# A change to a kernel

A Trainium2 kernel in raw Bass for eight cores. Each change is traced through the code before it is run; then its result is given, and at the end why.

## The inputs

From the reference program:

~~~python
D_MODEL = 1024
BATCH = 8
SEQ = 2048
DEPTH = 4
GRID_W = 64
CTX_LEN = 256
N_MIXERS = 3
Q_BLOCK = 128
ROPE_THETA = 10000.0
LN_EPS = 1e-5
RMS_EPS = 1e-6
NEG_INF = -1e30
A_HEADS = 8
A_KV_HEADS = 2
A_HEAD_DIM = 128
B_HEADS = 16
B_KV_HEADS = 4
B_HEAD_DIM = 64
WINDOW = 128
C_HEADS = 8
C_HEAD_DIM = 64
N_GROUPS = 4
EXPERTS_PER_GROUP = 8
EXPERT_FF = 512
TOP_K = 2
N_A = (DEPTH + 2) // 3
N_B = (DEPTH + 1) // 3
N_C = DEPTH // 3
DEEPNORM_ALPHA = (2.0 * DEPTH) ** 0.25
DEEPNORM_BETA = (8.0 * DEPTH) ** -0.25
kernel_name = 'hybrid_diffusion_backbone'
def setup_inputs(seed: int = 0) -> dict:
    key = jax.random.key(seed)
    ks = iter(jax.random.split(key, 32))
    D = D_MODEL
    def nrm(shape, scale):
        return jax.random.normal(next(ks), shape, jnp.float32) * scale
    a_qkv = (A_HEADS + 2 * A_KV_HEADS) * A_HEAD_DIM
    b_qkv = (B_HEADS + 2 * B_KV_HEADS) * B_HEAD_DIM
    c_qkv = 3 * 2 * C_HEADS * C_HEAD_DIM
    n_exp = N_GROUPS * EXPERTS_PER_GROUP
    return {
        'x': nrm((BATCH, SEQ, D), 1.0),
        'c': nrm((BATCH, D), 1.0),
        'ctx': nrm((BATCH, CTX_LEN, D), 1.0),
        'c_ctx': nrm((D,), 1.0),
        'w_mod': nrm((DEPTH, D, 6 * D), 0.5 * D ** -0.5),
        'b_mod': nrm((DEPTH, 6 * D), 0.02),
        'ln_gain': 1.0 + nrm((DEPTH, 2, D), 0.02),
        'ln_bias': nrm((DEPTH, 2, D), 0.02),
        'a_w_qkv': nrm((N_A, D, a_qkv), D ** -0.5),
        'a_q_gain': 1.0 + nrm((N_A, A_HEAD_DIM), 0.02),
        'a_k_gain': 1.0 + nrm((N_A, A_HEAD_DIM), 0.02),
        'a_w_o': nrm((N_A, A_HEADS * A_HEAD_DIM, D), DEEPNORM_BETA * (A_HEADS * A_HEAD_DIM) ** -0.5),
        'b_w_qkv': nrm((N_B, D, b_qkv), D ** -0.5),
        'b_sink': nrm((N_B, B_HEADS), 0.5),
        'b_w_o': nrm((N_B, B_HEADS * B_HEAD_DIM, D), DEEPNORM_BETA * (B_HEADS * B_HEAD_DIM) ** -0.5),
        'c_w_qkv': nrm((N_C, D, c_qkv), D ** -0.5),
        'c_lam_q1': nrm((N_C, C_HEAD_DIM), 0.1),
        'c_lam_k1': nrm((N_C, C_HEAD_DIM), 0.1),
        'c_lam_q2': nrm((N_C, C_HEAD_DIM), 0.1),
        'c_lam_k2': nrm((N_C, C_HEAD_DIM), 0.1),
        'c_subln_gain': 1.0 + nrm((N_C, 2 * C_HEAD_DIM), 0.02),
        'c_w_o': nrm((N_C, 2 * C_HEADS * C_HEAD_DIM, D), DEEPNORM_BETA * (2 * C_HEADS * C_HEAD_DIM) ** -0.5),
        'moe_w_group': nrm((DEPTH, D, N_GROUPS), D ** -0.5),
        'moe_b_group': nrm((DEPTH, N_GROUPS), 0.01),
        'moe_w_expert': nrm((DEPTH, D, n_exp), D ** -0.5),
        'moe_b_expert': nrm((DEPTH, n_exp), 0.01),
        'moe_w_gate': nrm((DEPTH, N_GROUPS, EXPERTS_PER_GROUP, D, EXPERT_FF), D ** -0.5),
        'moe_w_up': nrm((DEPTH, N_GROUPS, EXPERTS_PER_GROUP, D, EXPERT_FF), D ** -0.5),
        'moe_w_down': nrm((DEPTH, N_GROUPS, EXPERTS_PER_GROUP, EXPERT_FF, D), DEEPNORM_BETA * EXPERT_FF ** -0.5),
    }
~~~

## The kernel

This version passes the check below. Parts that the changes do not touch are left out, as marked.

~~~python
import contextlib
import itertools
import math
import numpy as np
import concourse.bass as bass
import concourse.mybir as mybir
from concourse.bass_utils import run_bass_kernel_spmd
F32 = mybir.dt.float32
BF16 = mybir.dt.bfloat16
I32 = mybir.dt.int32
AF = mybir.ActivationFunctionType
ALU = mybir.AluOpType
AX = mybir.AxisListType
D = 1024
SEQ = 2048
NCTX = 256
NT = SEQ + NCTX
NTILE = NT // 128
DEPTH = 4
ALPHA = (2.0 * DEPTH) ** 0.25
LN_EPS = 1e-5
RMS_EPS = 1e-6
THETA = 10000.0
ST = [(0, 512), (512, 512), (1024, 512), (1536, 512), (2048, 256)]
DMA_RING = 8
RING_OF = {"conv": 6}
def ring_len(name):
    return RING_OF.get(name, DMA_RING)
MAXB = 67
WSLOT = 12288
NSLOT = 6
CONV_US = 8.5
class _Op:
    __slots__ = ("eng", "fn", "deps", "dma", "sig", "dsem", "dval", "idx", "bg", "ring", "reg")
    def __init__(self, eng, fn, deps, dma, idx, ring):
        self.ring = ring
        self.reg = None
        self.eng = eng
        self.fn = fn
        self.deps = deps
        self.dma = dma
        self.sig = 0
        self.dsem = None
        self.dval = 0
        self.idx = idx
        self.bg = False
class Prog:
    ENGS = ("pe", "act", "dve", "pool", "sp")
    def __init__(self, nc):
        self.nc = nc
        self.ops = []
        self.last_w = {}
        self.readers = {}
        self.dma_hist = {}
        self.last_on = {}
        self.bar = {}
        self.cur = None
    def add(self, eng, fn, r=(), w=(), dma=False, bg=False, ring=None):
        deps = set()
        for b in r:
# ... lines 61 to 72 left out
        ring = ring or eng
        op = _Op(eng, fn, deps, dma, idx, ring)
        op.bg = bg
# ... lines 76 to 90 left out
        return idx
    def barrier(self):
        s = set(self.last_on.values())
        for h in self.dma_hist.values():
            s |= {d for d in h[-DMA_RING:] if not self.ops[d].bg}
        for e in self.ENGS:
            self.bar[e] = set(s) | self.bar.get(e, set())
    def pe(self, fn, r=(), w=()):
        return self.add("pe", fn, r, w)
    def act(self, fn, r=(), w=()):
        return self.add("act", fn, r, w)
    def dve(self, fn, r=(), w=()):
        return self.add("dve", fn, r, w)
    def pool(self, fn, r=(), w=()):
        return self.add("pool", fn, r, w)
    def dma(self, eng, fn, r=(), w=(), bg=False, ring=None):
        return self.add(eng, fn, r, w, dma=True, bg=bg, ring=ring)
    def emit(self):
# ... lines 109 to 121 left out
        cnt = {e: 0 for e in self.ENGS}
# ... lines 123 to 139 left out
        with contextlib.ExitStack() as es:
            csem = {e: es.enter_context(nc.semaphore("s_" + e)) for e in self.ENGS}
            dsem = {}
            for e in dcount:
                for k in range(min(ring_len(e), dcount[e])):
                    dsem[(e, k)] = es.enter_context(nc.semaphore("d_%s_%d" % (e, k)))
            block = es.enter_context(nc.Block())
            by_eng = {e: [op for op in ops if op.eng == e] for e in self.ENGS}
            def run(engname, eng):
                waited = {}
                held = {}
                def waits(deps, known):
                    for d in sorted(deps):
                        dop = ops[d]
                        if dop.dma:
                            sem, val, key = dsem[dop.dsem], dop.dval, ("d",) + dop.dsem
                        else:
                            sem, val, key = csem[dop.eng], dop.sig, ("c", dop.eng)
                        if known.get(key, 0) >= val:
                            continue
                        known[key] = val
                        eng.wait_ge(sem, val)
                def one(op, known):
                    waits([d for d in op.deps if ops[d].dma or op.dma or not (ops[d].eng == "pe" and engname == "pe")], known)
                    ins = op.fn(eng)
                    if op.dma:
                        ins.then_inc(dsem[op.dsem], 16)
                    elif op.sig:
                        ins.then_inc(csem[engname], 1)
# ... lines 169 to 199 left out
                if engname == "sp":
                    for e in self.ENGS:
                        if cnt[e] > 0 and e != "sp":
                            eng.wait_ge(csem[e], cnt[e])
                    for e in dcount:
                        if e.startswith("gx"):
# ... lines 206 to 212 left out
            def _(eng):
                run("pe", eng)
            @block.scalar
            def _(eng):
                run("act", eng)
            @block.vector
            def _(eng):
                run("dve", eng)
            @block.gpsimd
            def _(eng):
                run("pool", eng)
            @block.sync
            def _(eng):
                run("sp", eng)
def _consts():
    ident = np.eye(128, dtype=np.float32)
    def rmat(hd):
        nf = hd // 4
        R = np.zeros((128, 128), np.float32)
        for b in range(0, 128, hd):
            for ax in range(2):
                o = b + ax * 2 * nf
                for f in range(nf):
                    R[o + f, o + nf + f] = -1.0
                    R[o + nf + f, o + f] = 1.0
        return np.ascontiguousarray(R.T)
# ... lines 239 to 241 left out
        row = (t // 64).astype(np.float32)
# ... lines 243 to 272 left out
INPUT_SHAPES = {
# ... lines 274 to 284 left out
def build_nc(n_layers=DEPTH):
    nc = bass.Bass("TRN2", target_bir_lowering=False)
    I = {k: nc.dram_tensor(k, v, F32, kind="ExternalInput").ap() for k, v in INPUT_SHAPES.items()}
    out = nc.dram_tensor("out", [SEQ, D], F32, kind="ExternalOutput").ap()
    xs = nc.dram_tensor("xs_scr", [NT, D], F32, kind="Internal").ap()
    md = nc.dram_tensor("md_scr", [4, 2, 6 * D], F32, kind="Internal").ap()
    hd_ = nc.dram_tensor("h_scr", [NT, D], BF16, kind="Internal").ap()
    ys = nc.dram_tensor("y_scr", [MAXB * 128, D], F32, kind="Internal").ap()
    wc = [nc.dram_tensor("wc_scr%d" % k, [32, 128, WSLOT], BF16, kind="Internal").ap() for k in range(n_layers)]
    base = [16512]
    def alloc(name, shape, dt, off=None):
        nbytes = int(np.prod(shape[1:])) * (2 if dt == BF16 else 4)
        if off is None:
            off = base[0]
            base[0] += (nbytes + 63) // 64 * 64
        return nc.alloc_sbuf_tensor_at(name, shape, dt, offset=off)
# ... lines 301 to 306 left out
    sT = alloc("sT", [128, 8, 2], F32)
    modT = alloc("modT", [128, 8, 8], F32)
    small = alloc("small", [128, 64], F32)
    esb = alloc("esb", [128, 16], F32)
    lnp = alloc("lnp", [128, 2, D], F32)
    gb = alloc("gb", [128, 2, D], F32)
# ... lines 313 to 317 left out
    wts = alloc("wts", [128, 2, NTILE], F32)
    lst = alloc("lst", [128, MAXB], I32)
    btab = alloc("btab", [1, 68, 4], I32)
    rscr = alloc("rscr", [128, 64], F32)
    onesF = alloc("onesF", [1, 128], F32)
    W0 = base[0]
    KB = 1024
# ... lines 325 to 335 left out
    WBASE = W0
# ... lines 337 to 339 left out
    hrow = alloc("hrow", [128, 2, D], F32, W0 + 84 * KB)
# ... lines 341 to 359 left out
    assert NSLOT * WSLOT * 2 <= 144 * KB
    ohr = alloc("ohr", [128, 2 * NTILE, 128], BF16, W0 + 120 * KB)
    ohq = alloc("ohq", [128, 2 * NTILE, MAXB], BF16, W0 + 120 * KB + 9216)
    ohx = alloc("ohx", [128, 2 * NTILE, 2, MAXB], BF16, W0 + 120 * KB + 9216 + 4864)
    S = [alloc("S%d" % i, [128, 512], F32, M0 + 18 * KB + 2 * KB * i) for i in range(4)]
    hTf = alloc("hTf", [128, 8, 128], F32, M0 + 18 * KB + 2 * KB * 3)
    Ball = alloc("Ball", [128, 6, 512], BF16, M0 + 26 * KB)
    Bs = [Ball[:, i, :] for i in range(6)]
    xt = [alloc("xt%d" % i, [128, D], F32, o) for i, o in enumerate((M0 + 32 * KB, M0 + 36 * KB, W0 + 48 * KB, W0 + 52 * KB))]
    end = M0 + 40 * KB
    assert end <= 229344, end
    wm = [alloc("wm%d" % i, [128, 8, 512], F32, W0 + 16 * KB * i) for i in range(2)]
    m_sb = alloc("m_sb", [2, 6 * D], F32, W0 + 32 * KB)
    bm = alloc("bm", [2, 6 * D], F32, W0 + 56 * KB)
    psall = nc.alloc_psum_tensor("psall", [128, 4096], F32)
    ps = [psall[:, i * 512:(i + 1) * 512] for i in range(8)]
    PS = ["ps%d" % i for i in range(8)]
    P = Prog(nc)
    P.dma("sp", lambda e: e.dma_start(out=identF[:], in_=I["k_ident"]), w=["identF"])
    P.dma("pool", lambda e: e.dma_start(out=rt128[:], in_=I["k_rt128"]), w=["rt128"])
    P.dma("pool", lambda e: e.dma_start(out=rt64[:], in_=I["k_rt64"]), w=["rt64"])
    P.dve(lambda e: e.memset(ones_bf[:], 1.0), w=["ones_bf"])
    P.dve(lambda e: e.memset(onesF[:], 1.0), w=["onesF"])
    P.dma("sp", lambda e: e.dma_start(out=aux[:], in_=I["k_aux"]), w=["aux"])
    P.dma("pool", lambda e: e.dma_start(out=ltri[:], in_=I["k_aux"][:, 128:256]), w=["ltri"])
    P.dma("pool", lambda e: e.dma_start(out=identB[:], in_=I["k_ident"]), w=["identB"])
    P.dma("sp", lambda e: e.dma_start(out=cT[:, :, 0], in_=I["c"].rearrange("(c p) -> p c", p=128)), w=["cT"])
    P.dma("sp", lambda e: e.dma_start(out=cT[:, :, 1], in_=I["c_ctx"].rearrange("(c p) -> p c", p=128)), w=["cT"])
    P.act(lambda e: e.activation(out=sT[:], in_=cT[:], func=AF.Silu), r=["cT"], w=["sT"])
    cnt = 0
    for i in range(n_layers):
        for r_ in range(2):
            P.dma("sp", lambda e, i=i, r_=r_: e.dma_start(out=bm[r_:r_ + 1, :], in_=I["b_mod"][i:i + 1, :]), w=["bm"])
        for j in range(12):
            s = cnt % 2
            cnt += 1
            P.dma("sp", lambda e, i=i, j=j, s=s: e.dma_start(
                out=wm[s][:], in_=I["w_mod"][i][:, j * 512:(j + 1) * 512].rearrange("(c p) n -> p c n", p=128)),
                w=["wm%d" % s])
            pb = ps[j % 2]
            for kc in range(8):
                P.pe(lambda e, s=s, kc=kc, pb=pb: e.matmul(pb[0:2, :], lhsT=sT[:, kc, :], rhs=wm[s][:, kc, :],
                                                           start=(kc == 0), stop=(kc == 7)),
                     r=["sT", "wm%d" % s], w=[PS[j % 2]])
            P.dve(lambda e, j=j, pb=pb: e.tensor_tensor(out=m_sb[0:2, j * 512:(j + 1) * 512], in0=pb[0:2, :],
                                                        in1=bm[0:2, j * 512:(j + 1) * 512], op=ALU.add),
                  r=[PS[j % 2], "bm"], w=["m_sb"])
        P.dma("sp", lambda e, i=i: e.dma_start(out=md[i], in_=m_sb[0:2, :]), r=["m_sb"], w=["md%d" % i])
    P.barrier()
    prol = [True]
    def bcast_row(dst_ap, src_row, name, r=()):
        P.dma("sp", lambda e: e.dma_start(out=dst_ap, in_=src_row.rearrange("(o n) -> o n", o=1).broadcast_to([128, src_row.shape[0]])), r=r, w=[name])
    def load_mod(i):
        for slot, (v, row) in enumerate([(0, 0), (1, 0), (0, 1), (1, 1)]):
            P.dma("sp", lambda e, slot=slot, v=v, row=row: e.dma_start(
                out=modT[:, slot, :], in_=md[i][row, v * D:(v + 1) * D].rearrange("(c p) -> p c", p=128)),
                r=["md%d" % i], w=["modT%d" % slot])
        for slot in (1, 3):
            P.dve(lambda e, slot=slot: e.tensor_scalar(out=modT[:, slot, :], in0=modT[:, slot, :], scalar1=1.0,
                                                       scalar2=None, op0=ALU.add), r=["modT%d" % slot], w=["modT%d" % slot])
    def load_gate(i, v):
        for row in range(2):
            bcast_row(gb[:, row, :], md[i][row, v * D:(v + 1) * D], "gb%d" % row, r=["md%d" % i])
    def load_ln(i, j):
        bcast_row(lnp[:, 0, :], I["ln_gain"][i, j, :], "lnp0")
        bcast_row(lnp[:, 1, :], I["ln_bias"][i, j, :], "lnp1")
    def ln_stats(t, src, nm_src):
        o, z = 32 * (t % 2), "_%d" % (t % 2)
        st6 = rscr[:, o:o + 12].rearrange("p (a b) -> p a b", a=2)
        for h in range(2):
            P.dve(lambda e, h=h: e.bn_stats(out=st6[:, h, :], in_=src[:, h * 512:(h + 1) * 512]), r=[nm_src], w=["st6" + z])
        P.dve(lambda e: e.bn_aggr(out=rscr[:, o + 12:o + 14], in_=rscr[:, o:o + 12]), r=["st6" + z], w=["mv" + z])
        P.act(lambda e: e.activation(out=rscr[:, o + 14:o + 15], in_=rscr[:, o + 13:o + 14], func=AF.Ln, bias=small[:, 0:1], scale=1.0),
              r=["mv" + z, "small"], w=["sd" + z])
        P.act(lambda e: e.activation(out=rscr[:, o + 15:o + 16], in_=rscr[:, o + 14:o + 15], func=AF.Exp, scale=-0.5), r=["sd" + z], w=["rstd" + z])
    def ln_apply(t, src, dst, nm_src, nm_dst):
        o, z = 32 * (t % 2), "_%d" % (t % 2)
        P.dve(lambda e: e.tensor_scalar(out=rscr[:, o + 16:o + 17], in0=rscr[:, o + 12:o + 13], scalar1=rscr[:, o + 15:o + 16], scalar2=-1.0,
                                        op0=ALU.mult, op1=ALU.mult), r=["mv" + z, "rstd" + z], w=["nb" + z])
        P.act(lambda e: e.activation(out=dst, in_=src, func=AF.Identity, scale=rscr[:, o + 15:o + 16], bias=rscr[:, o + 16:o + 17]),
              r=[nm_src, "rstd" + z, "nb" + z], w=[nm_dst])
        P.pool(lambda e: e.tensor_tensor(out=dst, in0=dst, in1=lnp[:, 0, :], op=ALU.mult), r=[nm_dst, "lnp0"], w=[nm_dst])
        P.pool(lambda e: e.tensor_tensor(out=dst, in0=dst, in1=lnp[:, 1, :], op=ALU.add), r=[nm_dst, "lnp1"], w=[nm_dst])
    def build_hT_tile(src, nm_src, t, sc_slot, sh_slot, pb2):
        for c in range(8):
            pb = ps[pb2 + c // 4]
            P.pe(lambda e, c=c, pb=pb: e.transpose(out=pb[:, (c % 4) * 128:(c % 4 + 1) * 128],
                                                   in_=src[:, c * 128:(c + 1) * 128], identity=identF[:]),
                 r=[nm_src, "identF"], w=[PS[pb2 + c // 4]])
        for c in range(8):
            pb = ps[pb2 + c // 4]
            pin = pb[:, (c % 4) * 128:(c % 4 + 1) * 128]
            dst = hT[:, c, t * 128:(t + 1) * 128]
            if c < 4:
                P.act(lambda e, pin=pin, dst=dst, c=c: e.activation(out=dst, in_=pin, func=AF.Identity,
                                                                    scale=modT[:, sc_slot, c:c + 1],
                                                                    bias=modT[:, sh_slot, c:c + 1]),
                      r=[PS[pb2 + c // 4], "modT%d" % sc_slot, "modT%d" % sh_slot], w=["hT_%d_0" % t])
            else:
                P.dve(lambda e, pin=pin, dst=dst, c=c: e.tensor_scalar(out=dst, in0=pin, scalar1=modT[:, sc_slot, c:c + 1],
                                                                       scalar2=modT[:, sh_slot, c:c + 1], op0=ALU.mult,
                                                                       op1=ALU.add),
                      r=[PS[pb2 + c // 4], "modT%d" % sc_slot, "modT%d" % sh_slot], w=["hT_%d_1" % t])
    def hT_names(t0, n):
        return ["hT_%d_%d" % (t, z) for t in range(t0 // 128, (t0 + n) // 128) for z in range(2)]
    def wsrc_of(i):
        return [I["moe_w_gate"][i].rearrange("g e (p c) n -> (g e) p (c n)", c=8),
                I["moe_w_up"][i].rearrange("g e (p c) n -> (g e) p (c n)", c=8),
                I["moe_w_down"][i].rearrange("g e (p c) n -> (g e) p (c n)", c=4)]
    KCOLS = {0: 1536, 1: 1536, 2: 3072}
    wq_s = [None] + [nc.dram_tensor("wq_scr%d" % k, [128, 8 * KCOLS[k % 3]], BF16, kind="Internal").ap() for k in range(1, n_layers)]
    wo_s = [None] + [nc.dram_tensor("wo_scr%d" % k, [128, 8 * D], BF16, kind="Internal").ap() for k in range(1, n_layers)]
    cvq = []
    for i_ in range(n_layers):
        if i_:
            wi = [I["a_w_qkv"], I["b_w_qkv"], I["c_w_qkv"]][i_ % 3][i_ // 3].rearrange("(c p) n -> p c n", p=128)
            wo_i = [I["a_w_o"], I["b_w_o"], I["c_w_o"]][i_ % 3][i_ // 3].rearrange("(c p) n -> p c n", p=128)
            nk = KCOLS[i_ % 3]
            for c in range(0, 8, 2):
                cvq.append((i_ - 1, wq_s[i_][:, c * nk:(c + 2) * nk].rearrange("p (c n) -> p c n", c=2), wi[:, c:c + 2, :], "wqs%d" % i_))
            for c in range(0, 8, 4):
                cvq.append((i_ - 1, wo_s[i_][:, c * D:(c + 4) * D].rearrange("p (c n) -> p c n", c=4), wo_i[:, c:c + 4, :], "wos%d" % i_))
        for ex in range(32):
            for q in range(3):
                cvq.append((i_, wc[i_][ex][:, q * 4096:(q + 1) * 4096], wsrc_of(i_)[q][ex], "wc_%d_%d" % (i_, ex)))
    cvt = [0.0]
    def conv_one():
        _, dst, src, nm = cvq.pop(0)
        P.dma("pool", lambda e: e.dma_start(out=dst, in_=src, **({"max_dma_last_dim": 4096} if nm[1] == "c" else {})), w=[nm + "_%d" % len(cvq)], bg=True, ring="conv")
        cvn.setdefault(nm, []).append(nm + "_%d" % len(cvq))
    cvn = {}
    def conv_time(i, us):
        cvt[0] += us
        while cvt[0] >= CONV_US:
            cvt[0] -= CONV_US
            conv_some(i, 1)
    def conv_some(i, k):
        for _ in range(k):
            if cvq and cvq[0][0] <= i + 1:
                conv_one()
    def conv_flush(i):
        while cvq and cvq[0][0] <= i:
            conv_one()
    nblk = [0]
    def gather_tile(t):
        k = t % 4
        for q in range(2):
            P.dma("pool", lambda e, q=q: e.indirect_dma_start(
                out=yg[:, k, q, :], out_offset=None, in_=ys,
                in_offset=bass.IndirectOffsetOnAxis(ap=dest[:, q, t:t + 1], axis=0)),
                r=["dest"] + ["ys_%d" % b for b in range(nblk[0])], w=["yg%d_%d" % (k, q)])
    def load_x1(t):
        P.dma("sp", lambda e: e.dma_start(out=cx[t % 5][:], in_=xs[t * 128:(t + 1) * 128, :]), r=["xs_%d" % t], w=["cx%d" % (t % 5)])
    def combine_tile(t):
        k = t % 4
        row = 0 if t < 16 else 1
        if t == 0:
            for u in range(3):
                gather_tile(u)
                load_x1(u)
        if t + 3 < comb_tiles[0]:
            gather_tile(t + 3)
            load_x1(t + 3)
        y0, y1 = yg[:, k, 0, :], yg[:, k, 1, :]
        n0, n1, xn = "yg%d_0" % k, "yg%d_1" % k, "cx%d" % (t % 5)
        P.dve(lambda e: e.tensor_scalar(out=y0, in0=y0, scalar1=wts[:, 0, t:t + 1], scalar2=None, op0=ALU.mult),
              r=[n0, "wts"], w=[n0])
        P.dve(lambda e: e.scalar_tensor_tensor(out=y0, in0=y1, scalar=wts[:, 1, t:t + 1], in1=y0, op0=ALU.mult, op1=ALU.add),
              r=[n0, n1, "wts"], w=[n0])
        P.dve(lambda e: e.tensor_tensor(out=y0, in0=y0, in1=gb[:, row, :], op=ALU.mult), r=[n0, "gb%d" % row], w=[n0])
        P.dve(lambda e: e.scalar_tensor_tensor(out=cx[t % 5][:], in0=cx[t % 5][:], scalar=ALPHA, in1=y0, op0=ALU.mult, op1=ALU.add),
              r=[n0, xn], w=[xn])
    comb_tiles = [0]
    P.dve(lambda e: e.memset(small[:, 0:1], LN_EPS), w=["small"])
    P.dve(lambda e: e.memset(small[:, 1:2], RMS_EPS), w=["small"])
    def layer(i):
# ... lines 536 to 546 left out
        scale = hd ** -0.5
# ... lines 548 to 554 left out
        def x_load(t):
            if i == 0:
                src_d = I["x"][t * 128:(t + 1) * 128, :] if t < 16 else I["ctx"][(t - 16) * 128:(t - 15) * 128, :]
            else:
                src_d = xs[t * 128:(t + 1) * 128, :]
            P.dma("sp", lambda e: e.dma_start(out=xt[t % 4][:], in_=src_d), r=["xs_%d" % t], w=["xt%d" % (t % 4)])
        def p1a_a(t):
            if i == 0:
                for u in ([0, 1, 2] if t == 0 else [t + 2]):
                    if u < NTILE:
                        x_load(u)
            else:
                combine_tile(t)
                ln_stats(t, cx[t % 5][:], "cx%d" % (t % 5))
        def p1a_n(t):
            s = t % 4
            if i > 0:
                ln_apply(t, cx[t % 5][:], xt[s][:], "cx%d" % (t % 5), "xt%d" % s)
                P.dma("sp", lambda e, s=s, t=t: e.dma_start(out=xs[t * 128:(t + 1) * 128, :], in_=xt[s][:]),
                      r=["xt%d" % s], w=["xs_%d" % t])
        def p1a_b(t):
            s = t % 4
            lat = t < 16
            build_hT_tile(xt[s][:], "xt%d" % s, t, 1 if lat else 3, 0 if lat else 2, 2 * (t % 2))
        lag = 1 if i == 0 else 2
        for t in range(NTILE + lag):
            if t < NTILE:
                p1a_a(t)
            if 1 <= t < NTILE + 1:
                p1a_n(t - 1)
            if t >= lag:
                p1a_b(t - lag)
        P.barrier()
        P.dma("sp", lambda e: e.dma_start(out=cosT[:], in_=tabd[0]), w=["cosT"])
        load_gate(i, 2)
        load_ln(i, 0)
        P.dma("sp", lambda e: e.dma_start(out=wr[:, :, 0:4], in_=I["moe_w_group"][i].rearrange("(c p) n -> p c n", p=128)), w=["wr0"])
        P.dma("sp", lambda e: e.dma_start(out=wr[:, :, 4:36], in_=I["moe_w_expert"][i].rearrange("(c p) n -> p c n", p=128)), w=["wr1"])
        bcast_row(brb[:, 0:4], I["moe_b_group"][i, :], "brb0")
        bcast_row(brb[:, 4:36], I["moe_b_expert"][i, :], "brb1")
        if i + 1 < n_layers:
            load_mod(i + 1)
        P.dma("sp", lambda e: e.dma_start(out=sinT[:], in_=tabd[1]), w=["sinT"])
# ... lines 598 to 600 left out
        elif kind == 1:
            bcast_row(esb[:], I["b_sink"][0, :], "esb")
            P.act(lambda e: e.activation(out=esb[:], in_=esb[:], func=AF.Exp), r=["esb"], w=["esb"])
            P.dma("pool", lambda e: e.dma_start(out=maskb[:], in_=I["k_mask"]), w=["maskb"])
        else:
            lam_init = 0.8 - 0.6 * math.exp(-0.3 * i)
# ... lines 607 to 625 left out
        def nS():
            sidx[0] = (sidx[0] + 1) % 4
            return S[sidx[0]], "S%d" % sidx[0]
        def nB():
            bidx[0] = (bidx[0] + 1) % 6
            return Bs[bidx[0]], "B%d" % bidx[0]
        wcnt = [0]
        def load_wchunk(cols_list):
            s = wcnt[0] % 4
            wcnt[0] += 1
            for (d0, s0, n) in cols_list:
                P.dma("sp" if i else "pool", lambda e, s=s, d0=d0, s0=s0, n=n: e.dma_start(
                    out=wring[s][:, :, d0:d0 + n], in_=wqkv[:, :, s0:s0 + n]), r=cvn.get("wqs%d" % i, []),
                    w=["wring%d%s" % (s, "b" if d0 else "")])
            return wring[s], "wring%d" % s
        pcnt = [0]
        def proj_fm(wt, wnm, dstT, dst_c, dst_nm, mode):
            for (t0, n) in ST:
# ... lines 644 to 687 left out
                else:
# ... lines 689 to 701 left out
                    else:
                        P.act(lambda e, pA=pA, n=n, dst=dst: e.activation(out=dst, in_=pA[:, 0:n], func=AF.Identity), r=[nA], w=[dnm])
        def names_fm(nm, c, t0, n):
            res = []
            for (a, b) in ST:
                if a < t0 + n and t0 < a + b:
                    res.append("%s_%d_%d" % (nm, c, a))
            return res
        def plan(g):
            if kind == 0:
                ch = [([(0, (4 * g + j) * 128, 128)], qT, 4 * g + j, "qT", "A_q") for j in range(4)]
                ch.append(([(0, 1024 + g * 128, 128)], kT, 0, "kT", "A_k"))
            elif kind == 1:
                ch = [([(0, (4 * g + j) * 128, 128)], qT, 4 * g + j, "qT", "rope") for j in range(4)]
                ch += [([(0, 1024 + (2 * g + j) * 64, 64), (64, 1024 + (2 * g + j) * 64, 64)], kT, j, "kT", "rope") for j in range(2)]
            else:
                ch = [([(0, (4 * g + j) * 128, 128)], qT, 4 * g + j, "qT", "rope") for j in range(4)]
                ch += [([(0, 1024 + (4 * g + j) * 128, 128)], kT, j, "kT", "rope") for j in range(4)]
            return ch
        vcols, vsrc0, vstep = ((128, 1280, 128), (128, 1280, 128), (512, 2048, 512))[kind]
        def load_wv(g):
            vsrc = vsrc0 + g * vstep
            P.dma("sp" if i else "pool", lambda e: e.dma_start(
                out=wv[:, :, 0:vcols], in_=wqkv[:, :, vsrc:vsrc + vcols]), r=cvn.get("wqs%d" % i, []), w=["wv"])
        ahead = [load_wchunk(c[0]) for c in plan(0)[0:3]]
        for g in range(2):
# ... lines 728 to 757 left out
            def attend(groups, qk_fn, pv_fn, z_on, n, obanks, zbank, out_fn, us):
                conv_time(i, us)
                G = len(groups)
# ... lines 761 to 815 left out
                        def out_fn(h=h, t0=t0, n=n, ob=ob, zb=zb, qn=qn):
                            rz, rzn = nS()
                            P.act(lambda e: e.activation(out=rz[64:128, 0:n], in_=ps[zb][64:128, 0:n], func=AF.Identity), r=[PS[zb] + "_1"], w=[rzn])
                            P.dve(lambda e: e.tensor_tensor(out=rz[0:64, 0:n], in0=ps[zb][0:64, 0:n], in1=rz[64:128, 0:n], op=ALU.add),
                                  r=[PS[zb] + "_0", rzn], w=[rzn])
                            P.act(lambda e: e.activation(out=rz[0:64, 0:n], in_=rz[0:64, 0:n], func=AF.Ln), r=[rzn], w=[rzn])
                            P.act(lambda e: e.activation(out=rz[0:64, 0:n], in_=rz[0:64, 0:n], func=AF.Exp, scale=-1.0), r=[rzn], w=[rzn])
                            for u in range(2):
                                P.dve(lambda e, u=u: e.tensor_tensor(out=qT[64 * u:64 * u + 64, h, t0:t0 + n], in0=ps[ob][64 * u:64 * u + 64, 0:n],
                                                                     in1=rz[0:64, 0:n], op=ALU.mult), r=[PS[ob], rzn], w=[qn])
# ... lines 826 to 845 left out
                        def out_fn(qc=qc, t0=t0, n=n, obs=obs, qn=qn):
                            for m in range(2):
                                h = 2 * qc + m
                                ph = 64 * m
                                zs, zsn = nS()
                                P.act(lambda e, m=m, h=h, zs=zs: e.activation(out=zs[64:128, 0:n], in_=ps[obs[m]][64:128, 0:n], func=AF.Ln,
                                                                              bias=esb[64:128, h:h + 1], scale=1.0), r=[PS[obs[m]], "esb"], w=[zsn])
                                P.act(lambda e, zs=zs: e.activation(out=zs[64:128, 0:n], in_=zs[64:128, 0:n], func=AF.Exp, scale=-1.0), r=[zsn], w=[zsn])
                                P.dve(lambda e, m=m, ph=ph, zs=zs: e.tensor_tensor(out=qT[ph:ph + 64, qc, t0:t0 + n], in0=ps[obs[m]][0:64, 0:n],
                                                                                   in1=zs[64:128, 0:n], op=ALU.mult), r=[PS[obs[m]], zsn], w=[qn])
# ... lines 856 to 918 left out
        def p3_a(t):
# ... lines 920 to 927 left out
            for half in range(2):
                py, pyn = ps[half], PS[half]
                for c in range(8):
                    P.pe(lambda e, c=c, py=py, t=t, half=half: e.matmul(py[:], lhsT=qT[:, c, t * 128:(t + 1) * 128],
                                                                         rhs=w_o[:, c, half * 512:(half + 1) * 512],
                                                                         start=(c == 0), stop=(c == 7)),
                         r=["w_o"] + qn, w=[pyn])
                tb, tbn = S[half], "S%d" % half
                P.dve(lambda e, tb=tb, py=py, half=half, lat=lat: e.tensor_tensor(out=tb[:], in0=py[:], in1=gb[:, 0 if lat else 1, half * 512:(half + 1) * 512],
                                                                                   op=ALU.mult), r=[pyn, "gb%d" % (0 if lat else 1)], w=[tbn])
                P.dve(lambda e, tb=tb, t=t, half=half, s=s: e.scalar_tensor_tensor(out=xr[t % 4][:, half * 512:(half + 1) * 512],
                                                                                    in0=xt[s][:, half * 512:(half + 1) * 512], scalar=ALPHA,
                                                                                    in1=tb[:], op0=ALU.mult, op1=ALU.add),
                      r=[tbn, "xt%d" % s], w=["xr%d" % (t % 4)])
        def p3_ln(t):
            nm = "xr%d" % (t % 4)
            ln_apply(t, xr[t % 4][:], xr[t % 4][:], nm, nm)
            P.dma("sp", lambda e: e.dma_start(out=xs[t * 128:(t + 1) * 128, :], in_=xr[t % 4][:]), r=[nm], w=["xs_%d" % t])
        def load_hrow(row):
            for q, v in ((0, 4), (1, 3)):
                P.dma("sp", lambda e, q=q, v=v: e.dma_start(
                    out=hrow[:, q, :], in_=md[i][row, v * D:(v + 1) * D].rearrange("(o n) -> o n", o=1).broadcast_to([128, D])),
                    r=["md%d" % i], w=["hrow%d" % q])
        def load_static(ex):
            P.dma("sp", lambda e: e.dma_start(out=wbuf[:, ex * WSLOT:(ex + 1) * WSLOT], in_=wc[i][ex]), r=cvn["wc_%d_%d" % (i, ex)], w=["Ws%d" % ex], bg=True, ring="wld")
        load_hrow(0)
        for ex in range(2):
            load_static(ex)
        def p3_b(t):
            k = t % 2
            if t == 16:
                load_hrow(1)
            P.dve(lambda e: e.scalar_tensor_tensor(out=hF[k][:], in0=hrow[:, 0, :], scalar=1.0, in1=xr[t % 4][:], op0=ALU.add, op1=ALU.mult),
                  r=["hrow0", "xr%d" % (t % 4)], w=["hF%d" % k])
            P.dve(lambda e: e.tensor_tensor(out=hF[k][:], in0=hF[k][:], in1=hrow[:, 1, :], op=ALU.add),
                  r=["hrow1", "hF%d" % k], w=["hF%d" % k])
            P.act(lambda e: e.activation(out=hB[k][:], in_=hF[k][:].rearrange("p (k c) -> p c k", c=8), func=AF.Identity),
                  r=["hF%d" % k], w=["hB%d" % k])
            P.dma("sp", lambda e: e.dma_start(out=hd_[t * 128:(t + 1) * 128, :], in_=hB[k][:].rearrange("p c k -> p (c k)")),
                  r=["hB%d" % k], w=["hd_%d" % t])
            pb2 = 2 + 2 * k
            for c in range(8):
                pb = ps[pb2 + c // 4]
# ... lines 971 to 991 left out
        NB = MAXB if need_ctx else 63
# ... lines 993 to 1005 left out
    def route(T, NB):
        A = [x[:, 0:T, :] for x in rA]
        B = [x[:, 0:T] for x in rB]
        R = ["rt"]
        def dv(fn, r=(), w=()):
            P.dve(fn, r=R + list(r), w=R + list(w))
        def tt(out, a, b, op, r=(), w=()):
            dv(lambda e: e.tensor_tensor(out=out, in0=a, in1=b, op=op), r, w)
        def red(out, a, op):
            dv(lambda e: e.tensor_reduce(out=out, in_=a, axis=AX.X, op=op))
        def b3(x, n):
            return x.unsqueeze(2).broadcast_to([128, T, n])
        def row3(x, n):
            return x.unsqueeze(1).broadcast_to([128, T, n])
        G = Lall[:, 0:T, 0:4]
# ... lines 1021 to 1023 left out
        tt(g1, G, b3(gmax, 4), ALU.subtract, w=["ge"])
# ... lines 1025 to 1043 left out
        tt(dl_, m2, m1, ALU.subtract, w=["dl_"])
# ... lines 1045 to 1071 left out
        tt(Pre, Pre, Rk, ALU.add, r=["Rk"])
# ... lines 1073 to 1126 left out
    def moe(NB, li):
        preg = {}
        i_of = [li]
        def free_vals(e, vals):
            vc = e.get_value_cache()
            for x in vals:
                h = vc.lookup(x)
                if h is not None:
                    e.free_register(h.val)
        def drop(e, v, k):
            a = v + k if k else v
            free_vals(e, ([a] if k else []) + [a * 2, a * 2 + WBASE])
        def dmm(e, out_ap, lhsT, v, k, start, stop):
            ins = e.matmul(out_ap, lhsT=lhsT, rhs=wbuf[:, bass.ds(v + k, 512)], start=start, stop=stop)
            drop(e, v, k)
            return ins
        def gath(j):
            k = j % 4
            P.dma("pool", lambda e: e.indirect_dma_start(out=xg[k][:], out_offset=None, in_=hd_,
                                                         in_offset=bass.IndirectOffsetOnAxis(ap=lst[:, j:j + 1], axis=0)),
                  r=["lst"] + ["hd_%d" % t for t in range(comb_tiles[0])], w=["xg%d_%d" % (li, k)], bg=True, ring="gx%d" % li)
        def wload(j):
            def go(e):
                if "r" not in preg:
                    preg["r"] = [e.alloc_register("wl%d_%d" % (z, li)) for z in range(3)]
                e.reg_load(preg["r"], btab[0:1, j, 0:3])
                ve, vf, vs = (e.snap(preg["r"][0], min_val=0, max_val=31), e.snap(preg["r"][1], min_val=0, max_val=1),
                              e.snap(preg["r"][2], min_val=0, max_val=(NSLOT - 1) * WSLOT))
                src = wc[li][bass.ds(ve, 1)].rearrange("o p n -> (o p) n")
                ins = e.dma_start(out=wbuf[:, bass.ds(vs, WSLOT)], in_=src, cond=vf)
                drop(e, vs, 0)
                x = src.offset
                free_vals(e, [x, x * vf, x * vf + vf, x * vf + vf + -1, (x * vf + vf + -1) * 2, ve, vf, vs])
                return ins
            P.dma("sp", go, r=["btab"] + [z for ex in range(32) for z in cvn["wc_%d_%d" % (li, ex)]], w=["Wt%d" % j, "Bk%d" % (j - NSLOT)], bg=True, ring="wld")
        def stA(j):
            k, x = j % 4, j % 2
            for c in range(8):
                P.pe(lambda e, c=c: e.transpose(out=ps[6].bitcast(BF16)[:, c * 128:(c + 1) * 128], in_=xg[k][:, c * 128:(c + 1) * 128], identity=identB[:]),
                     r=["xg%d_%d" % (li, k), "identB"], w=[PS[6]])
            src = ps[6].bitcast(BF16)
            if P.cur is None:
                P.act(lambda e: e.activation(out=xT[x][:].rearrange("p c n -> p (c n)"), in_=src, func=AF.Identity), r=[PS[6]], w=["xT%d" % x])
            else:
                P.dve(lambda e: e.tensor_copy(out=xT[x][:].rearrange("p c n -> p (c n)"), in_=src), r=[PS[6]], w=["xT%d" % x])
        def stB(j):
            x = j % 2
            deps = ["Ws%d" % ex for ex in range(min(j + 1, NSLOT))] + (["Wt%d" % j] if j >= NSLOT else [])
            for q in range(2):
                pb, pn = ps[2 * q + x], PS[2 * q + x]
                for c in range(8):
                    def f(e, q=q, c=c, pb=pb):
                        if q == 0 and c == 0:
                            if "p" not in preg:
                                preg["p"] = [e.alloc_register("ws%d_%d" % (z, li)) for z in range(3)]
                                preg["pv"] = {}
                            r = preg["p"][j % 3]
                            if j % 3 in preg["pv"]:
                                e.free_register(preg["pv"][j % 3].val)
                            e.reg_load(r, btab[0:1, j, 2:3])
                            preg["pv"][j % 3] = e.snap(r, min_val=0, max_val=(NSLOT - 1) * WSLOT)
                        v = preg["pv"][j % 3]
                        return dmm(e, pb[:], xT[x][:, c, :], v, q * 4096 + c * 512, c == 0, c == 7)
# ... lines 1190 to 1194 left out
        def stC(j):
            x = j % 2
            pt = ps[7].bitcast(BF16)
            for c in range(4):
                P.pe(lambda e, c=c: e.transpose(out=pt[:, c * 128:(c + 1) * 128], in_=hid[x][:, c, :], identity=identB[:]),
                     r=["hid%d" % x, "identB"], w=[PS[7]])
            P.dve(lambda e: e.tensor_copy(out=hidT[x][:].rearrange("p c n -> p (c n)"), in_=pt[:, 0:512]), r=[PS[7]], w=["hidT%d" % x])
        def stD(j):
            x = j % 2
            for half in range(2):
                pb, pn = ps[4 + half], PS[4 + half]
                for c in range(4):
                    def f(e, c=c, pb=pb, half=half):
                        v = preg["pv"][j % 3]
                        return dmm(e, pb[:], hidT[x][:, c, :], v, 8192 + c * 1024 + half * 512, c == 0, c == 3)
# ... lines 1210 to 1217 left out
        def at(blk, fn):
            P.cur = (str(li), blk, btab[0:1, 0, 3:4], btw[0]) if blk >= minb else None
            fn(blk)
# ... lines 1221 to 1236 left out
        P.cur = None
# ... lines 1238 to 1250 left out
_CONSTS = None
def kernel(**inputs):
    global _CONSTS
    if _CONSTS is None:
        _CONSTS = _consts()
# ... lines 1256 to 1260 left out
        src = _CONSTS[k] if k.startswith("k_") else inputs[k]
# ... lines 1262 to 1272 left out
~~~

## The check

Each version is built for the chip and then run in the instruction-level simulator with its race detector on. The run must end, and the outputs must be finite and agree with the reference within bounds. A version can fail by a data race, a semaphore race, a deadlock, NaN or inf, wrong values, a read of memory that it has not written, or a refusal by the build. The simulator fills memory that was never written with NaN and refuses most reads of bytes that still belong to an earlier tile. The race detector takes semaphore waits and drains, with what follows from them, as order. Queue order serves between TensorE's matmuls and transposes, except in the row-tile case below; on another engine it does not order a compute instruction's write after an earlier compute instruction's read, whatever the distance. It also counts as data races, when nothing orders them, two engines on one PSUM bank and 32-partition quadrant, reads included; two matmuls from different row tiles of one tiling mode into one bank and quadrant; and two Pool instructions in which different Q7 cores both read or both write the same 16 partitions, the cores being counted from each operand's start partition. A wait on an engine's compute instruction covers its earlier compute instructions. Most reads of SBUF or PSUM bytes last written under another tensor's name are refused, padding included.

## Change 1, to the kernel above

~~~diff
--- before.py
+++ after.py
@@ -368,9 +368,9 @@
     xt = [alloc("xt%d" % i, [128, D], F32, o) for i, o in enumerate((M0 + 32 * KB, M0 + 36 * KB, W0 + 48 * KB, W0 + 52 * KB))]
     end = M0 + 40 * KB
     assert end <= 229344, end
-    wm = [alloc("wm%d" % i, [128, 8, 512], F32, W0 + 16 * KB * i) for i in range(2)]
-    m_sb = alloc("m_sb", [2, 6 * D], F32, W0 + 32 * KB)
-    bm = alloc("bm", [2, 6 * D], F32, W0 + 56 * KB)
+    wm = [alloc("wm%d" % i, [128, 8, 512], F32, W0 + o * KB) for i, o in enumerate((20, 56, 0, 108, 124))]
+    m_sb = [alloc("m_sb%d" % i, [2, 512], F32, W0 + 36 * KB + 2 * KB * i) for i in range(4)]
+    bm = [alloc("bm%d" % i, [2, 512], F32, W0 + (44, 46, 140, 142)[i] * KB) for i in range(4)]
     psall = nc.alloc_psum_tensor("psall", [128, 4096], F32)
     ps = [psall[:, i * 512:(i + 1) * 512] for i in range(8)]
     PS = ["ps%d" % i for i in range(8)]
@@ -386,26 +386,41 @@
     P.dma("sp", lambda e: e.dma_start(out=cT[:, :, 0], in_=I["c"].rearrange("(c p) -> p c", p=128)), w=["cT"])
     P.dma("sp", lambda e: e.dma_start(out=cT[:, :, 1], in_=I["c_ctx"].rearrange("(c p) -> p c", p=128)), w=["cT"])
     P.act(lambda e: e.activation(out=sT[:], in_=cT[:], func=AF.Silu), r=["cT"], w=["sT"])
-    cnt = 0
-    for i in range(n_layers):
-        for r_ in range(2):
-            P.dma("sp", lambda e, i=i, r_=r_: e.dma_start(out=bm[r_:r_ + 1, :], in_=I["b_mod"][i:i + 1, :]), w=["bm"])
-        for j in range(12):
-            s = cnt % 2
-            cnt += 1
-            P.dma("sp", lambda e, i=i, j=j, s=s: e.dma_start(
-                out=wm[s][:], in_=I["w_mod"][i][:, j * 512:(j + 1) * 512].rearrange("(c p) n -> p c n", p=128)),
-                w=["wm%d" % s])
-            pb = ps[j % 2]
+    class ModRun:
+        def __init__(self, chunks, bufs):
+            self.q, self.bufs, self.loaded, self.done = list(chunks), bufs, 0, 0
+            self.fill()
+        def fill(self):
+            while self.loaded < len(self.q) and self.loaded < self.done + len(self.bufs):
+                i, j = self.q[self.loaded]
+                b = self.bufs[self.loaded % len(self.bufs)]
+                z = mcnt[0] % 4
+                mcnt[0] += 1
+                mz[(i, j)] = z
+                P.dma("sp", lambda e, i=i, j=j, b=b: e.dma_start(
+                    out=wm[b][:], in_=I["w_mod"][i][:, j * 512:(j + 1) * 512].rearrange("(c p) n -> p c n", p=128)), w=["wm%d" % b])
+                self.loaded += 1
+        def step(self):
+            if self.done >= len(self.q):
+                return
+            self.fill()
+            i, j = self.q[self.done]
+            b = self.bufs[self.done % len(self.bufs)]
+            z = mz[(i, j)]
+            pb, pn = ps[4 + j % 2], PS[4 + j % 2]
+            P.dma("sp", lambda e: e.dma_start(out=bm[z][:], in_=I["b_mod"][i:i + 1, j * 512:(j + 1) * 512].broadcast_to([2, 512])), w=["bm%d" % z])
             for kc in range(8):
-                P.pe(lambda e, s=s, kc=kc, pb=pb: e.matmul(pb[0:2, :], lhsT=sT[:, kc, :], rhs=wm[s][:, kc, :],
-                                                           start=(kc == 0), stop=(kc == 7)),
-                     r=["sT", "wm%d" % s], w=[PS[j % 2]])
-            P.dve(lambda e, j=j, pb=pb: e.tensor_tensor(out=m_sb[0:2, j * 512:(j + 1) * 512], in0=pb[0:2, :],
-                                                        in1=bm[0:2, j * 512:(j + 1) * 512], op=ALU.add),
-                  r=[PS[j % 2], "bm"], w=["m_sb"])
-        P.dma("sp", lambda e, i=i: e.dma_start(out=md[i], in_=m_sb[0:2, :]), r=["m_sb"], w=["md%d" % i])
-    P.barrier()
+                P.pe(lambda e, kc=kc: e.matmul(pb[0:2, :], lhsT=sT[:, kc, :], rhs=wm[b][:, kc, :], start=(kc == 0), stop=(kc == 7)),
+                     r=["sT", "wm%d" % b], w=[pn])
+            P.dve(lambda e: e.tensor_tensor(out=m_sb[z][:], in0=pb[0:2, :], in1=bm[z][:], op=ALU.add), r=[pn, "bm%d" % z], w=["m_sb%d" % z])
+            P.dma("sp", lambda e: e.dma_start(out=md[i][:, j * 512:(j + 1) * 512], in_=m_sb[z][:]), r=["m_sb%d" % z], w=["md%d_%d" % (i, j)])
+            self.done += 1
+    mcnt, mz = [0], {}
+    def mdn(i, v):
+        return ["md%d_%d" % (i, 2 * v), "md%d_%d" % (i, 2 * v + 1)]
+    mods = ModRun([(k, j) for k in range(min(2, n_layers)) for j in range(12)], [0, 1, 2, 3, 4])
+    for _ in range(4):
+        mods.step()
     prol = [True]
     def bcast_row(dst_ap, src_row, name, r=()):
         P.dma("sp", lambda e: e.dma_start(out=dst_ap, in_=src_row.rearrange("(o n) -> o n", o=1).broadcast_to([128, src_row.shape[0]])), r=r, w=[name])
@@ -413,13 +428,13 @@
         for slot, (v, row) in enumerate([(0, 0), (1, 0), (0, 1), (1, 1)]):
             P.dma("sp", lambda e, slot=slot, v=v, row=row: e.dma_start(
                 out=modT[:, slot, :], in_=md[i][row, v * D:(v + 1) * D].rearrange("(c p) -> p c", p=128)),
-                r=["md%d" % i], w=["modT%d" % slot])
+                r=mdn(i, v), w=["modT%d" % slot])
         for slot in (1, 3):
             P.dve(lambda e, slot=slot: e.tensor_scalar(out=modT[:, slot, :], in0=modT[:, slot, :], scalar1=1.0,
                                                        scalar2=None, op0=ALU.add), r=["modT%d" % slot], w=["modT%d" % slot])
     def load_gate(i, v):
         for row in range(2):
-            bcast_row(gb[:, row, :], md[i][row, v * D:(v + 1) * D], "gb%d" % row, r=["md%d" % i])
+            bcast_row(gb[:, row, :], md[i][row, v * D:(v + 1) * D], "gb%d" % row, r=mdn(i, v))
     def load_ln(i, j):
         bcast_row(lnp[:, 0, :], I["ln_gain"][i, j, :], "lnp0")
         bcast_row(lnp[:, 1, :], I["ln_bias"][i, j, :], "lnp1")
@@ -434,13 +449,11 @@
         P.act(lambda e: e.activation(out=rscr[:, o + 15:o + 16], in_=rscr[:, o + 14:o + 15], func=AF.Exp, scale=-0.5), r=["sd" + z], w=["rstd" + z])
     def ln_apply(t, src, dst, nm_src, nm_dst):
         o, z = 32 * (t % 2), "_%d" % (t % 2)
-        P.dve(lambda e: e.tensor_scalar(out=rscr[:, o + 16:o + 17], in0=rscr[:, o + 12:o + 13], scalar1=rscr[:, o + 15:o + 16], scalar2=-1.0,
-                                        op0=ALU.mult, op1=ALU.mult), r=["mv" + z, "rstd" + z], w=["nb" + z])
-        P.act(lambda e: e.activation(out=dst, in_=src, func=AF.Identity, scale=rscr[:, o + 15:o + 16], bias=rscr[:, o + 16:o + 17]),
-              r=[nm_src, "rstd" + z, "nb" + z], w=[nm_dst])
-        P.pool(lambda e: e.tensor_tensor(out=dst, in0=dst, in1=lnp[:, 0, :], op=ALU.mult), r=[nm_dst, "lnp0"], w=[nm_dst])
-        P.pool(lambda e: e.tensor_tensor(out=dst, in0=dst, in1=lnp[:, 1, :], op=ALU.add), r=[nm_dst, "lnp1"], w=[nm_dst])
-    def build_hT_tile(src, nm_src, t, sc_slot, sh_slot, pb2):
+        P.dve(lambda e: e.scalar_tensor_tensor(out=dst, in0=src, scalar=rscr[:, o + 12:o + 13], in1=lnp[:, 0, :],
+                                               op0=ALU.subtract, op1=ALU.mult), r=[nm_src, "mv" + z, "lnp0"], w=[nm_dst])
+        P.dve(lambda e: e.scalar_tensor_tensor(out=dst, in0=dst, scalar=rscr[:, o + 15:o + 16], in1=lnp[:, 1, :],
+                                               op0=ALU.mult, op1=ALU.add), r=[nm_dst, "rstd" + z, "lnp1"], w=[nm_dst])
+    def build_hT_tile(src, nm_src, t, sc_slot, sh_slot, pb2, n_act):
         for c in range(8):
             pb = ps[pb2 + c // 4]
             P.pe(lambda e, c=c, pb=pb: e.transpose(out=pb[:, (c % 4) * 128:(c % 4 + 1) * 128],
@@ -450,16 +463,16 @@
             pb = ps[pb2 + c // 4]
             pin = pb[:, (c % 4) * 128:(c % 4 + 1) * 128]
             dst = hT[:, c, t * 128:(t + 1) * 128]
-            if c < 4:
+            if c < n_act:
                 P.act(lambda e, pin=pin, dst=dst, c=c: e.activation(out=dst, in_=pin, func=AF.Identity,
                                                                     scale=modT[:, sc_slot, c:c + 1],
                                                                     bias=modT[:, sh_slot, c:c + 1]),
-                      r=[PS[pb2 + c // 4], "modT%d" % sc_slot, "modT%d" % sh_slot], w=["hT_%d_0" % t])
+                      r=[PS[pb2 + c // 4], "modT%d" % sc_slot, "modT%d" % sh_slot], w=["hT_%d_%d" % (t, c // 4)])
             else:
                 P.dve(lambda e, pin=pin, dst=dst, c=c: e.tensor_scalar(out=dst, in0=pin, scalar1=modT[:, sc_slot, c:c + 1],
                                                                        scalar2=modT[:, sh_slot, c:c + 1], op0=ALU.mult,
                                                                        op1=ALU.add),
-                      r=[PS[pb2 + c // 4], "modT%d" % sc_slot, "modT%d" % sh_slot], w=["hT_%d_1" % t])
+                      r=[PS[pb2 + c // 4], "modT%d" % sc_slot, "modT%d" % sh_slot], w=["hT_%d_%d" % (t, c // 4)])
     def hT_names(t0, n):
         return ["hT_%d_%d" % (t, z) for t in range(t0 // 128, (t0 + n) // 128) for z in range(2)]
     def wsrc_of(i):
@@ -485,7 +498,7 @@
     cvt = [0.0]
     def conv_one():
         _, dst, src, nm = cvq.pop(0)
-        P.dma("pool", lambda e: e.dma_start(out=dst, in_=src, **({"max_dma_last_dim": 4096} if nm[1] == "c" else {})), w=[nm + "_%d" % len(cvq)], bg=True, ring="conv")
+        P.dma("pool", lambda e: e.dma_start(out=dst, in_=src), w=[nm + "_%d" % len(cvq)], bg=True, ring="conv")
         cvn.setdefault(nm, []).append(nm + "_%d" % len(cvq))
     cvn = {}
     def conv_time(i, us):
@@ -522,8 +535,7 @@
             load_x1(t + 3)
         y0, y1 = yg[:, k, 0, :], yg[:, k, 1, :]
         n0, n1, xn = "yg%d_0" % k, "yg%d_1" % k, "cx%d" % (t % 5)
-        P.dve(lambda e: e.tensor_scalar(out=y0, in0=y0, scalar1=wts[:, 0, t:t + 1], scalar2=None, op0=ALU.mult),
-              r=[n0, "wts"], w=[n0])
+        P.act(lambda e: e.activation(out=y0, in_=y0, func=AF.Identity, scale=wts[:, 0, t:t + 1]), r=[n0, "wts"], w=[n0])
         P.dve(lambda e: e.scalar_tensor_tensor(out=y0, in0=y1, scalar=wts[:, 1, t:t + 1], in1=y0, op0=ALU.mult, op1=ALU.add),
               r=[n0, n1, "wts"], w=[n0])
         P.dve(lambda e: e.tensor_tensor(out=y0, in0=y0, in1=gb[:, row, :], op=ALU.mult), r=[n0, "gb%d" % row], w=[n0])
@@ -575,15 +587,20 @@
         def p1a_b(t):
             s = t % 4
             lat = t < 16
-            build_hT_tile(xt[s][:], "xt%d" % s, t, 1 if lat else 3, 0 if lat else 2, 2 * (t % 2))
+            build_hT_tile(xt[s][:], "xt%d" % s, t, 1 if lat else 3, 0 if lat else 2, 2 * (t % 2), 4 if i == 0 else 8)
+        run = mods if i == 0 else ModRun([(i + 1, j) for j in range(12 if 1 <= i < n_layers - 1 else 0)], [0, 1])
         lag = 1 if i == 0 else 2
         for t in range(NTILE + lag):
+            if i == 0 or t >= 2:
+                run.step()
             if t < NTILE:
                 p1a_a(t)
             if 1 <= t < NTILE + 1:
                 p1a_n(t - 1)
             if t >= lag:
                 p1a_b(t - lag)
+        while run.done < len(run.q):
+            run.step()
         P.barrier()
         P.dma("sp", lambda e: e.dma_start(out=cosT[:], in_=tabd[0]), w=["cosT"])
         load_gate(i, 2)
@@ -947,7 +964,7 @@
             for q, v in ((0, 4), (1, 3)):
                 P.dma("sp", lambda e, q=q, v=v: e.dma_start(
                     out=hrow[:, q, :], in_=md[i][row, v * D:(v + 1) * D].rearrange("(o n) -> o n", o=1).broadcast_to([128, D])),
-                    r=["md%d" % i], w=["hrow%d" % q])
+                    r=mdn(i, v), w=["hrow%d" % q])
         def load_static(ex):
             P.dma("sp", lambda e: e.dma_start(out=wbuf[:, ex * WSLOT:(ex + 1) * WSLOT], in_=wc[i][ex]), r=cvn["wc_%d_%d" % (i, ex)], w=["Ws%d" % ex], bg=True, ring="wld")
         load_hrow(0)
~~~

### Trace

1. The hunks in order.
 - Allocation: `wm` becomes five 16 KB buffers at W0+20, 56, 0, 108, 124 KB. `m_sb` becomes four 2 KB tiles at W0+36..44 KB. `bm` becomes four 2 KB tiles at W0+44, 46, 140, 142 KB.
 - Prologue: a `ModRun` class with `fill` and `step` uses banks 4 and 5 and names `md{i}_{j}`. Four steps run first, and the barrier is removed.
 - `load_mod`, `load_gate`, `load_hrow` read `mdn(i, v)`.
 - `ln_apply`: two DVE `scalar_tensor_tensor` calls replace one DVE, one ACT and two Pool instructions.
 - `build_hT_tile`: `n_act` splits the work, and names go by `c // 4`.
 - `conv_one`: `max_dma_last_dim` is dropped.
 - `combine_tile`: the first multiply moves to ACT.
 - `layer`: `run.step()` is interleaved in the first phase and drained before its barrier.

2. Do the new buffers overlap each other? `wm` covers 20-36, 56-72, 0-16, 108-124 and 124-140. `m_sb` covers 36-44. `bm` covers 44-48 and 140-144. All are disjoint, and all lie inside the 144 KB that `wbuf` spans. `xt[2]` and `xt[3]` are at 48-56, which the new layout leaves free. The old `m_sb` at 32-56 did cover them, so the old barrier was needed there. `xt[0]` and `xt[1]` are at M0+32 KB and up.

3. What else is live in layer 0's first phase? `hT` is written; it takes 8·2304·2 = 36864 bytes = 36 KB. Its offset is left out. The gap between 72 and 108 KB is exactly 36 KB. `hrow` at 84-92 KB is used only in the later phase. For layers above 0, `cx` (5·4 = 20 KB) and `yg` (32 KB) are live too, and the new runs use only buffers [0, 1]. That leaves 0-20 and 108-140, exactly their sizes. The offsets are not printed, so this is a fit and not a proof.

4. The run by hand. The constructor loads chunks 0..4 into wm 0, 1, 2, 3, 4. Step 0 calls `fill` (5 < 0+5 is false), loads bm0, runs eight matmuls on `ps[4]`, adds and stores `md0_0`. Step 1 calls `fill`: chunk 5 goes to wm0, whose readers are step 0's matmuls, registered under `wm0`. The write therefore carries that wait. z goes 0,1,2,3,0 in step order, so `bm0` is rewritten in step 4 after step 0's reader by name, and `m_sb0` after its store. `mcnt` and `mz` are bound before the first `ModRun` object exists. The lambdas in `step` close over per-call locals, and `fill` uses default arguments.

5. Are all md chunks written before their readers are recorded? `load_mod(0)` needs v = 0 and 1, thus chunks 0..3; four steps have recorded those. Its call is left out, but it can only follow the definition, which comes after the steps. Layer 0 does 19 loop steps, for 23, and the `while` does number 24. `load_gate(0, 2)` and `load_mod(1)` follow that. Layer 1 computes chunks of layer 2: 18 steps are offered (t = 2..19) for 12 chunks. Layer 2 does layer 3, and layer 3 has an empty queue. `load_hrow` with v = 4 and 3 needs chunks 6..9, all done. Closed by `while run.done < len(run.q)`.

6. Do wm0 and wm1 overwrite expert weights of the previous layer? The constructor issues DMAs at once. `Ws`/`Wt` names do not link to `wm`. The printed stretch from `x_load` to the loop holds no barrier, while the old loop already wrote `cx`, `yg`, `xt` and `hT` over `wbuf`. A barrier, if present, must thus precede this stretch and cover the constructor too; its line is left out. PE readers come under `last_on`. The background weight loads are excluded from barriers, but each block's matmuls wait on its load through `deps`. The conditional form lies in left-out lines and is not judged.

7. PSUM. `build_hT_tile` uses `2 * (t % 2)` and the next bank, so banks 0..3. `step` uses 4 and 5, with PE writing and DVE reading under the same bank name. `combine_tile` uses none. No cross-engine sharing is left unnamed. Output partitions 0:2 with columns 0:512 fill one bank, and the first matmul has `start=True`, so old written-bits do not matter.

8. Removed barrier: which prologue writers lose their wait? identF, sT, modT, small and xt all carry names. The barrier after the first phase takes the last 8 DMAs per ring, including in layer 0 the last four md stores, and the last instruction per engine. Left-out `add` lines record ring reuse; nothing printed contradicts that coverage. Every dependency points backward in program order, so the in-order SP queue forms no cycle.

9. `ln_apply`: (src − mean)·gain, then ·rstd + bias, equals the old result. The DVE pair is a read after write on one engine. The Trainium skill page on VectorE says a DRAIN does not make that safe, but `one` skips waits only between PE instructions, so a wait is emitted. In-place operation is same-element. All operands are fp32 in SBUF from partition 0, the scalars are [128, 1]. `mv` and `rstd` are rewritten by `ln_stats` two tiles later and carry the new readers. The dropped `nb` column has no printed reader.

10. `combine_tile` on ACT: `scale` is a per-partition fp32 pointer, a form the Trainium skill page on ScalarE allows. It waits on `n0` and `wts`. The next DVE instruction reads `n0`. The gather for t+3 writes slot (t+3)%4, the slot of t−1, behind its DVE readers by name.

11. `n_act`: with 4, c = 0..3 go to ACT as `_0` and 4..7 to DVE as `_1`, as before. With 8, ACT writes both names, and `hT_names` covers both.

12. `conv_one`: both sides keep 4096 elements per row, 16 KB of fp32 cast to bf16 on the Pool queue, where casts belong. The argument alters only how runs are cut. Even rows cut to 512 elements give 128·8 = 1024 runs. The Trainium skill does not say what the default is; the wq and wo conversions already use it.

13. `b_mod[i:i+1, ...].broadcast_to([2, 512])` repeats a source only, which is fine. `m_sb` [2,512] matches `md[i][:, 512 columns]`.

14. Weighing: no printed line yields a failure. The riskiest new access is the DMA into `wm[0]` and `wm[1]` during layers 1 and 2, beside `cx`, `yg`, `xt` and `hT`. What bounds it is `[0, 1]` in the `ModRun` call, with offsets whose gaps match those tensors' sizes exactly. The residual risk is the unprinted offsets. The forecast is a pass.

Verdict before the run: it passes the check (chance of passing: 84 in 100).

### Result

The version passed the check.

## Why change 1 passed

A near version read memory that it had not written, or went out of bounds:

~~~text
RuntimeError: Attempt to read data for sbuf tensor wm0_162 (id: 125) accessed memory that's uninitialized
~~~

From that version to this one:

~~~diff
--- before.py
+++ after.py
@@ -398,5 +398,5 @@
                 mcnt[0] += 1
                 mz[(i, j)] = z
-                P.dma("sp", lambda e: e.dma_start(
+                P.dma("sp", lambda e, i=i, j=j, b=b: e.dma_start(
                     out=wm[b][:], in_=I["w_mod"][i][:, j * 512:(j + 1) * 512].rearrange("(c p) n -> p c n", p=128)), w=["wm%d" % b])
                 self.loaded += 1
~~~

The place most easily broken is the preload in `ModRun.fill`. `self.fill()` in the constructor records five loads in one `while` loop, but `P.dma` stores the lambda and `one` runs it later through `op.fn(eng)`. The line that keeps each load on its own chunk is `lambda e, i=i, j=j, b=b:`, which copies the values when the load is recorded.

The near version had plain `lambda e:`. Its first five lambdas shared the locals of one `fill` call, left at i=0, j=4, b=4. All five then wrote `wm[4]`, while the tracker was still told `wm0` to `wm4`. The dependencies looked complete, yet step 0's matmuls on `wm[0]` read bytes nobody had written, as the message about `wm0_162` says. The next load of buffer 0, chunk 5, is recorded in step 1, after those matmuls. The rule comes from the code and Python's late binding; the refusal comes from the message.

The lambdas in `step` need no such defaults except `kc`, since each call of `step` has its own `i`, `j`, `b`, `z`. With the first barrier gone, the printed layout also keeps `wm`, `m_sb` and `bm` off `xt[2]` and `xt[3]` at 48 to 56 KB, and `mdn` ties each reader to its two chunks.

The trace in hindsight. Step 4 decided it: it noted that "`fill` uses default arguments", the exact difference from the near version, though it did not say that five deferred lambdas would otherwise share one `b`. The recount agrees: 4 + 19 = 23 steps and a 24th in the `while`, 18 steps offered for 12 chunks in layer 1, and banks 0 to 3 beside 4 and 5.

Steps 3 and 6 rested on left-out offsets and an assumed earlier barrier; step 8 rested on left-out `add` lines, and step 12 on an unstated default. The pass settles these for the simulator and this check; on a chip they are not run.

To carry over. When a change records several deferred DMA lambdas inside one loop, check that every loop variable is bound at recording, because the declared buffer names can be right while the closure writes only the last buffer.
